# A change to a kernel

A Trainium2 kernel in raw Bass. Each change is traced through the code before it is run; then its result is given, and at the end why.

## The inputs

From the reference program:

~~~python
D_MODEL = 1024
BATCH = 1
SEQ = 1024
DEPTH = 1
DEC_BATCH = 8
DEC_SEQ = 1
PAST_LEN = 1024
PAGE_SIZE = 128
HEAD_DIM = 64
N_HEADS = D_MODEL // HEAD_DIM
N_KV_HEADS = 4
ROT_DIM = HEAD_DIM // 4
ROPE_THETA = 500000.0
IDX_HEADS = 8
IDX_DIM = 64
TOPK_MAX = 256
Q_BLOCK = 128
SSM_HEAD_DIM = 64
SSM_HEADS = D_MODEL // SSM_HEAD_DIM
D_INNER = SSM_HEADS * SSM_HEAD_DIM
SSM_GROUPS = 4
D_STATE = 128
CONV_W = 4
CONV_DIM = D_INNER + 2 * SSM_GROUPS * D_STATE
SSD_CHUNK = 128
D_FF = 4 * D_MODEL
EPS = 1e-6
ATTN_W = N_HEADS * HEAD_DIM
KV_W = N_KV_HEADS * HEAD_DIM
IN_WIDTHS = (ATTN_W, KV_W, KV_W, IDX_HEADS * IDX_DIM, IDX_DIM, IDX_HEADS, D_INNER, CONV_DIM, SSM_HEADS, D_MODEL, D_MODEL)
D_IN_PROJ = ATTN_W + 2 * KV_W + IDX_HEADS * IDX_DIM + IDX_DIM + IDX_HEADS + D_INNER + CONV_DIM + SSM_HEADS + 2 * D_MODEL
kernel_name = "dsa_ssd_gated_hybrid_decode_step"
~~~

The reference program's inputs, by name, type and shape:

~~~text
x_prompt: float32 [1, 1024, 1024]
x_sample: float32 [8, 1, 1024]
cache_k: float32 [1, 80, 128, 4, 64]
cache_v: float32 [1, 80, 128, 4, 64]
cache_idx_k: float32 [1, 80, 128, 64]
state_conv: float32 [1, 8, 3, 2048]
state_ssm: float32 [1, 8, 16, 64, 128]
page_table: int32 [8, 8]
c_prompt: float32 [1, 1024]
c_sample: float32 [8, 1024]
w_ada: float32 [1, 1024, 6144]
b_ada: float32 [1, 6144]
norm1_w: float32 [1, 1024]
w_in: float32 [1, 1024, 7256]
conv_w: float32 [1, 4, 2048]
conv_b: float32 [1, 2048]
dt_bias: float32 [1, 16]
a_log: float32 [1, 16]
d_skip: float32 [1, 16]
ssm_norm_w: float32 [1, 1024]
w_out: float32 [1, 1024, 1024]
norm2_w: float32 [1, 1024]
w_up: float32 [1, 1024, 4096]
w_down: float32 [1, 4096, 1024]
final_norm_w: float32 [1024]
~~~

## The kernel

This version passes the check below. Parts that the changes do not touch are left out, as marked.

~~~python
from contextlib import ExitStack
import concourse.bass as bass
from concourse import mybir
from concourse.alu_op_type import AluOpType as ALU
F32 = mybir.dt.float32
F32R = mybir.dt.float32r
I32 = mybir.dt.int32
ACT = mybir.ActivationFunctionType
AX = mybir.AxisListType.X
P = 128
D = 1024
T = 1024
NB = 8
TT = T + NB
W3 = TT // 3
KT = D // P
NT = T // P
# ... lines 18 to 27 left out
K_ID, K_ONE, K_HALF, K_LE, K_GT, K_DIAG, K_GE, K_COS, K_SIN = 0, 128, 256, 384, 512, 640, 768, 896, 896 + TT
# ... lines 29 to 48 left out
def program(nc, x_prompt, x_sample, cache_k, cache_v, cache_idx_k, state_conv, state_ssm, page_table,
# ... lines 50 to 54 left out
    with ExitStack() as ctx:
        def sem(name):
            return ctx.enter_context(nc.semaphore(name))
        def sb(name, shape, dt=F32, where=ctx):
            return where.enter_context(nc.sbuf_tensor(name, shape, dt))
        d_x = nc.dram_tensor("scr_x", (KT, P, TT), F32).ap()
        d_q = nc.dram_tensor("scr_q", (KT, P, TT), F32).ap()
        d_z = nc.dram_tensor("scr_z", (KT, P, TT), F32).ap()
        d_g = nc.dram_tensor("scr_g", (2 * KT, P, TT), F32).ap()
        d_c = nc.dram_tensor("scr_c", (2 * KT, P, TT), F32).ap()
        pj = ctx.enter_context(nc.psum_tensor("pj", [P, 2, 3, 512], F32))
        px = ctx.enter_context(nc.psum_tensor("px", [P, 2, 512], F32))
        pjf = [pj[:, s].rearrange("p a b -> p (a b)") for s in range(2)]
        pxf = px[:].rearrange("p a b -> p (a b)")
        cst = sb("cst", [P, K_END])
        ident, ones, halves = cst[:, K_ID:K_ID + P], cst[:, K_ONE:K_ONE + P], cst[:, K_HALF:K_HALF + P]
# ... lines 71 to 106 left out
        s_natd = [sem("s_natd0"), sem("s_natd1")]
        s_is, s_ir, s_ia = sem("s_is"), sem("s_ir"), sem("s_ia")
        s_out = sem("s_out")
        n_out = [0]
        def store(eng, dst, src):
            eng.dma_start(dst, src).then_inc(s_out, 16)
# ... lines 113 to 156 left out
        def split_block(pool, parts, kt, hs, link):
# ... lines 158 to 165 left out
            for n, (a, c0, c1) in enumerate(parts):
                ins = pool.tensor_tensor(wlo[:, hs, 0:kt, c0:c1], a, whi[:, hs, 0:kt, c0:c1].bitcast(F32), ALU.subtract)
# ... lines 168 to 175 left out
        def products(pe, hs, kt, ahi, alo):
            for n in range(3):
                c = slice(n * W3, n * W3 + W3)
                for k in range(kt):
                    for m, (w, a) in enumerate(((whi, ahi), (whi, alo), (wlo, ahi))):
                        ins = pe.matmul(pj[:, hs, n, 0:W3], w[:, hs, k], a[:, k, c],
                                        start=(k == 0 and m == 0), stop=(k == kt - 1 and m == 2))
            ins.then_inc(s_mm, 1)
        def first_products(pe, ahi, alo, ready):
            for k in range(KT):
                ready(k)
                for hs in range(2):
                    for n in range(3):
                        c = slice(n * W3, n * W3 + W3)
                        for m, (w, a) in enumerate(((whi, ahi), (whi, alo), (wlo, ahi))):
                            ins = pe.matmul(pj[:, hs, n, 0:W3], w[:, hs, k], a[:, k, c],
# ... lines 192 to 200 left out
        prod = [pj[:, s, :, 0:W3] for s in range(2)]
# ... lines 202 to 225 left out
            m8 = sb("m8", [P, 8], F32, A)
            dtx = sb("dtx", [P, 4, (NT + 1) * 16], F32, A)
            scn = E[0:24].rearrange("p a b -> p (a b)")[:, 0:2 * D]
            crow = ROT[0:9, 0:D]
            mod_rows = O[0:9, 0, 0:512]
            xin = O[:, :, 0:D]
            crst = E[0:11].rearrange("p a b -> p (a b)")[:, 0:2 * D]
        with ExitStack() as Bs:
            M = sb("M", [P, KT, TT], F32, Bs)
            gates = sb("gates", [P, 2, KT, NB], F32, Bs)
            k_hh = [w[:].rearrange("p u k n -> p u (k n)") for w in (whi, wlo)]
            k_lo = sb("k_lo", [P, 2, T], F32R, Bs)
            with ExitStack() as B1:
                xb = sb("xb", [P, 2, 16, P], F32, B1)
                zc, gc = (raw[:, s].rearrange("p (s k t) -> p s k t", s=2, k=KT) for s in range(2))
                dtc = sb("dtc", [P, 2, 16], F32, B1)
                dac = sb("dac", [P, 2, 16], F32, B1)
                ex = sb("ex", [P, 48], F32, B1)
                xdt = sb("xdt", [P, 16, 64], F32, B1)
                xw = sb("xw", [P, 16, 64], F32, B1)
                Bn = sb("Bn", [P, 4, P], F32, B1)
                cbm = sb("cbm", [P, 4, P], F32, B1)
                SM = sb("SM", [P, 2, 4, P], F32, B1)
                Lx = sb("Lx", [P, 2, 4, P], F32, B1)
                ML = sb("ML", [P, 2, 4, P], F32, B1)
                ST = sb("ST", [P, D], F32, B1)[:]
                yn = sb("yn", [P, D], F32, B1)[:]
                gg = sb("gg", [P, 2, KT, P], F32, B1)[:]
# ... lines 254 to 260 stand in the diff
                Pr = sb("Pr", [P, 2, D], F32, B2)
                PT = sb("PT", [P, 2, D], F32, B2)
                an = sb("an", [P, D], F32, B2)
                mx = sb("mx", [P, P], F32, B2)
# ... lines 265 to 270 stand in the diff
                sg = sb("sg", [P, 4, KT, NB], F32, B3)
                scol = sb("scol", [P, 8], F32, B3)
                qz = sb("qz", [P, NB * 2 * P + 272], F32, B3)
                iqz = sb("iqz", [64, NB * 64 + 72], F32, B3)
                bwt = sb("bwt", [8, 64], F32, B3)[:]
                m8b = sb("m8b", [P, 8], F32, B3)
                bwz = sb("bwz", [64, 8], F32, B3)
                sS, sP = sb("sS", [P, L], F32, B3)[:], sb("sP", [P, L], F32, B3)[:]
                sT = sb("sT", [P, 9, P], F32, B3)
                vrow = sb("vrow", [1, NB, 256], F32, B3)[:]
            with ExitStack() as B4:
                S0 = sb("S0", [P, 2, KT, P], F32, B4)
                S1 = sb("S1", [P, 2, KT, P], F32, B4)
                S2 = sb("S2", [P, 2, KT, P], F32, B4)
                S3 = sb("S3", [P, KT, P], F32, B4)
                BX = sb("BX", [P, 8, 64], F32, B4)
                sq4 = sb("sq4", [P, 12, KT, NB], F32, B4)
                dT = sb("dT", [16, 2, NB], F32, B4)
        R.close()
        with ExitStack() as C:
            ahi = sb("ahi", [P, KT, TT], F32R, C)
            RC = sb("RC", [P, TT], F32, C)
            tmp8 = sb("tmp8", [P, 2, NB], F32, C)
            zero = sb("zero", [P, P], F32, C)[:]
            sb("room", [P, REGION + TT - (KT * TT + TT + 2 * NB + P)], F32, C)
            sb("keep_M", [P, KT, TT], F32, C)
            u_hi = sb("u_hi", [P, 2, 2, TT], F32R, C)
            alo = sb("alo", [P, KT, TT], F32R, C)
# ... lines 299 to 308 left out
        def norm_sums(pe, sq, n):
            for k in range(KT):
                pe.wait_ge(s_sq, 8 * n + k + 1)
                for c in range(3):
                    ins = pe.matmul(pj[:, 1, c, 0:W3], ones, sq[:, k % 2, c * W3:(c + 1) * W3],
# ... lines 314 to 330 left out
        def norm_hi(act, dst, hi, n):
            for k in range(KT):
                act.wait_ge(s_h, 2 * (8 * n + k) + 2)
                act.activation(hi[:, k], dst[:, k % 2, 0:TT], ACT.Copy).then_inc(s_hh, 1)
        def norm_lo(pool, dst, hi, lo, n):
            for k in range(KT):
                pool.wait_ge(s_hh, 8 * n + k + 1)
                pool.tensor_tensor(lo[:, k], dst[:, k % 2, 0:TT], hi[:, k].bitcast(F32), ALU.subtract).then_inc(s_hl, 1)
# ... lines 339 to 407 left out
        def pe_phase_a(pe):
            pe.wait_ge(s_cst, 16)
            pe.wait_ge(s_csil, 1)
            for k in range(KT):
                ins = pe.transpose(px[:, 0, k * 9:k * 9 + 9], crow[:, k * P:k * P + P], ident[0:9, 0:9])
            pe.wait_ge(s_par, 16 * N_PAR)
            pe.transpose(px[:, 0, 72:168], rows[:], ident[0:96, 0:96])
            pe.transpose(px[:, 0, 168:232], rowb[:], ident[0:64, 0:64])
            for m in range(16):
                ins = pe.transpose(px[:, 1, m * 24:m * 24 + 24], scn[:, m * P:m * P + P], ident[0:24, 0:24])
            ins.then_inc(s_ptr, 1)
            for t in range(NT + 1):
# ... lines 420 to 423 left out
                for k in range(KT):
                    ins = pe.transpose(pjf[t % 2][:, k * P:k * P + w], xin[0:w, t % 2, k * P:k * P + P], ident[0:w, 0:w])
# ... lines 426 to 429 left out
            with pe.Fori(0, N_ADA // 2) as i:
                for s in range(2):
                    pe.wait_ge(s_raw[s], i * 16 + 16)
                    v = raw[:, s].rearrange("p (k n) -> p k n", k=KT)
                    for k in range(KT):
                        ins = pe.matmul(pj[0:9, 0, s, 0:256], cT[:, k], v[:, k], start=(k == 0), stop=(k == KT - 1))
                    ins.then_inc(s_ada, 1)
                for s in range(2):
                    pe.wait_ge(s_arow, i * 2 + (s + 1))
                    for b in range(2):
                        ins = pe.matmul(px[:, 0, bass.ds(i * 36 + (s * 18 + b * 9), 9)],
                                        mod_rows[:, s * 256 + b * P:s * 256 + b * P + P], ident[0:9, 0:9], start=True, stop=True)
# ... lines 442 to 448 left out
            for t in range(NT + 1):
# ... lines 450 to 453 left out
                for j in range(2):
                    pe.transpose(o[0:w, j * P:j * P + P], kT[:, j, t * P:t * P + w], ident)
                    pe.transpose(o[0:w, 256 + j * P:256 + j * P + P], vT[:, j, t * P:t * P + w], ident)
                pe.transpose(o[0:w, 512:576], ikT[0:64, t * P:t * P + w], ident[0:64, 0:64])
                pe.transpose(o[0:w, 576:624], mT[0:48, t * P:t * P + w], ident[0:48, 0:48]).then_inc(s_tr, 1)
# ... lines 459 to 472 left out
            for m in range(16):
                if m % 8 == 0:
                    o = pjf[m // 8]
                ins = pe.transpose(o[0:11, (m % 8) * P:(m % 8) * P + P], xraw[:, m], ident)
# ... lines 477 to 479 left out
        def act_phase_a(act, link):
            act.wait_ge(s_crow, 32)
            act.activation(crow, crow, ACT.Silu).then_inc(s_csil, 1)
            for t in range(NT + 1):
                w = P if t < NT else NB
                act.wait_ge(s_xt, t + 1)
                act.activation(xT[:, :, t * P:t * P + w], pjf[t % 2][:, 0:D].rearrange("p (k t) -> p k t", k=KT)[:, :, 0:w],
                               ACT.Copy).then_inc(s_xe, 1)
# ... lines 488 to 493 left out
            with act.Fori(0, N_ADA // 2) as i:
                for s in range(2):
                    act.wait_ge(s_ada, i * 2 + (s + 1))
                    act.activation(mod_rows[:, s * 256:s * 256 + 256], pj[0:9, 0, s, 0:256], ACT.Copy).then_inc(s_arow, 1)
# ... lines 498 to 505 left out
            def rope_in(b, r):
# ... lines 507 to 510 left out
                act.activation(three(E[:, s]), prod[s], ACT.Copy).then_inc(s_ev, 1)
            r = 0
            act.wait_ge(s_ss, 8)
            for b in range(10):
# ... lines 515 to 517 left out
                else:
                    act.wait_ge(s_mm, b + 1)
                    if b < 8:
                        act.wait_ge(s_xs, 16)
                        act.activation(three(vT[:, b - 6]), prod[b % 2], ACT.Copy).then_inc(s_ev, 1)
                    else:
                        act.activation(three(mT[:]), prod[b % 2], ACT.Copy).then_inc(s_ev, 1)
            for t in range(NT + 1):
                w, s = (P if t < NT else NB), t % 2
                act.wait_ge(s_tr, t + 1)
                if t >= 2:
                    act.wait_ge(s_natd[s], 48 * (t // 2))
                    act.wait_ge(s_nat, 2 * t - 2)
                act.activation(nst[0:w, s, 0:512], pjf[s][0:w, 0:512], ACT.Copy).then_inc(s_te, 1)
                act.activation(nst[0:w, s, 512:624], pjf[s][0:w, 512:624], ACT.Copy).then_inc(s_te, 1)
# ... lines 533 to 540 left out
                for dst, src in zip(outs, (nst[0:w, s, 0:256], nst[0:w, s, 256:512], nst[0:w, s, 512:576])):
                    act.dma_start(dst, src).then_inc(s_natd[s], 16)
# ... lines 543 to 576 left out
            def conv_out(m):
# ... lines 578 to 580 left out
                link(act.activation(convS[:, m], E[:, s, T:TT], ACT.Copy))
                put(s, d_c[m], E[:, s])
            for m in range(16):
# ... lines 584 to 588 left out
                link(act.activation(three(O[:, s, 3:3 + TT]), prod[s], ACT.Copy))
# ... lines 590 to 597 left out
            for j in range(2):
                link(act.activation(crst[:, j * 512:j * 512 + 512].rearrange("r (u a d) -> r a u d", u=2, a=4),
                                    pjf[0][0:11, j * 512:j * 512 + 512].rearrange("r (a u d) -> r a u d", u=2, a=4), ACT.Copy))
            link(act.activation(crst[:, D:2 * D], pjf[1][0:11, 0:D], ACT.Copy))
# ... lines 602 to 604 left out
            act.wait_ge(s_out, 48)
            return gates_at
        def dve_phase_a(dve, link):
            dve.wait_ge(s_ptr, 1)
            dve.tensor_copy(cT[:], px[:, 0, 0:72].rearrange("p (k c) -> p k c", k=KT)).then_inc(s_pte, 1)
            dve.tensor_copy(par[:], px[:, 0, 72:168]).then_inc(s_pte, 1)
            dve.tensor_copy(taps[:], px[:, 0, 168:232]).then_inc(s_pte, 1)
            dve.tensor_copy(scT[:], px[:, 1, 0:384].rearrange("p (m c) -> p m c", m=16)).then_inc(s_pte, 1)
# ... lines 613 to 616 left out
            link(dve.tensor_tensor(modT[:], px[:, 0, 0:432].rearrange("p (m c) -> p m c", m=48),
# ... lines 618 to 652 left out
            dve.sem_inc(s_dtx, 1)
# ... lines 654 to 670 left out
            dve.wait_ge(s_natd[0], 48 * 5)
            dve.wait_ge(s_natd[1], 48 * 4)
# ... lines 673 to 724 left out
        SD = {n: sem("ssd_" + n) for n in (
            "dtc", "cum", "ex", "xt", "xdt", "bn", "xw", "cb", "cbm", "mask", "seg", "decay", "ml", "y", "yo", "dst",
            "yn", "st", "yt", "xd", "g", "sq", "ss", "rt", "gcw", "done", "stt", "ste")}
# ... lines 728 to 732 left out
        def sp_ssd(sp):
            c3, z3, g3 = (d.rearrange("m p t -> p m t") for d in (d_c, d_z, d_g))
            def load(s, c0):
                sp.dma_start(xb[:, s], c3[:, :, bass.ds(c0, P)]).then_inc(s_cin[s], 16)
                sp.dma_start(zc[:, s], z3[:, :, bass.ds(c0, P)]).then_inc(s_cin[s], 16)
                sp.dma_start(gc[:, s], g3[:, KT:2 * KT, bass.ds(c0, P)]).then_inc(s_cin[s], 16)
# ... lines 739 to 742 left out
            sp.wait_ge(s_out, 48)
# ... lines 744 to 750 left out
        def chunks(eng, chunk, link=None, per=0):
# ... lines 752 to 762 left out
        def pe_ssd(pe):
            def squares(at, j):
                if j == 0:
                    pe.wait_ge(SD["sq"], at(1, 0))
                for a in range(4):
                    ins = pe.matmul(px[:, 0, j * P:j * P + P], halves, xD[:, 4 * j + a], start=(a == 0), stop=(a == 3))
                if j == 1:
                    ins.then_inc(SD["ss"], 1)
            def chunk(at, s, i, later):
# ... lines 772 to 774 left out
                for m in range(KT):
                    pe.transpose(pjf[0][:, m * P:m * P + P], xb[:, s, m], ident)
                for g in range(4):
                    ins = pe.transpose(pj[:, 0, 2, g * P:g * P + P], xb[:, s, 8 + g], ident)
                ins.then_inc(SD["xt"], 1)
                for g in range(4):
                    ins = pe.matmul(pj[:, 1, 2, g * P:g * P + P], xb[:, s, 8 + g], xb[:, s, 12 + g], start=True, stop=True)
# ... lines 782 to 785 left out
                for n, m in enumerate((le, gt, ones)):
                    ins = pe.matmul(px[:, 1, 16 * n:16 * n + 16], m, dac[:, s], start=True, stop=True)
                ins.then_inc(SD["cum"], 1)
                for g in range(5):
                    if g < 4:
# ... lines 791 to 797 left out
                        for h in range(4):
                            ins = pe.matmul(pj[:, g % 2, 2, h * P:h * P + P], SM[:, g % 2, h], le, start=True, stop=True)
# ... lines 800 to 824 left out
                for m in range(KT):
                    ins = pe.transpose(pjf[0][:, m * P:m * P + P], yn[:, m * P:m * P + P], ident)
                ins.then_inc(SD["yt"], 1)
            pe.wait_ge(s_out, 48)
# ... lines 829 to 833 left out
            for m in range(KT):
                ins = pe.transpose(pjf[0][:, m * P:m * P + P], ST[:, m * P:m * P + P], ident)
            ins.then_inc(SD["stt"], 1)
        def act_ssd(act, link):
            act_keys(act)
            def root(at, first=False):
                act.wait_ge(SD["ss"], at(1, 0))
                if not first:
                    act.wait_ge(SD["done"], at(1, -1))
                act.activation(rt[:], px[:, 0, 0:256].rearrange("p (j t) -> p j t", j=2), ACT.Sqrt, bias=eps[:],
                               scale=1.0 / 256).then_inc(SD["rt"], 1)
            def chunk(at, s, i, later):
                act.wait_ge(SD["xt"], at(1, 1))
                act.activation(Bn[:], pj[:, 0, 2].rearrange("p (g n) -> p g n", g=4), ACT.Copy).then_inc(SD["bn"], 1)
                act.wait_ge(SD["cum"], at(1, 1))
                act.activation(ex[:], px[:, 1, 0:48], ACT.Exp).then_inc(SD["ex"], 1)
                for g in range(4):
# ... lines 851 to 853 left out
                    act.activation(Lx[:, g % 2], pj[:, g % 2, 2].rearrange("p (h n) -> p h n", h=4), ACT.Exp
# ... lines 855 to 863 left out
            act.activation(yn[:], pjf[0][:, 0:D], ACT.Copy).then_inc(SD["ste"], 1)
            act.wait_ge(SD["ste"], 1)
            store(act, ssm_prompt[0, 0].rearrange("(m h) p n -> (h p) m n", m=KT), yn[:].rearrange("p (m n) -> p m n", m=KT))
            act.wait_ge(s_out, 64)
# ... lines 868 to 889 left out
        def dve_ssd(dve, link):
# ... lines 891 to 897 left out
            def norm(at, s, cols):
# ... lines 899 to 904 left out
                ins.then_inc(SD["done"], 1)
# ... lines 906 to 909 left out
            def chunk(at, s, i, later):
# ... lines 911 to 917 left out
                dve.tensor_tensor(cbm[:], pj[:, 1, 2].rearrange("p (g n) -> p g n", g=4),
# ... lines 919 to 937 left out
                    ins = dve.tensor_tensor(in_blocks(yn, j), by_head(pjf[0], j),
                                            ex[:, 8 * j:8 * j + 8].rearrange("p (u a) -> p u a", u=2).unsqueeze(3).broadcast_to([P, 2, 4, 64]),
                                            ALU.mult)
                    link(ins)
                link(dve.tensor_tensor(in_blocks(yn, 0), in_blocks(yn, 0), by_head(pjf[1], 0), ALU.add))
                dve.tensor_tensor(in_blocks(yn, 1), in_blocks(yn, 1), by_head(pjf[1], 1), ALU.add).then_inc(SD["yn"], 1)
                st3 = ST.rearrange("p (h d) -> p h d", d=64)
                link(dve.tensor_tensor(st3, st3, ex[:, 32:48].unsqueeze(2).broadcast_to([P, 16, 64]), ALU.mult))
                dve.wait_ge(SD["yt"], at(1, 1))
                dve.wait_ge(SD["xd"], at(1, 1))
                dve.tensor_tensor(gg[:, s], pjf[0][:, 0:D].rearrange("p (k t) -> p k t", k=KT), xD, ALU.add).then_inc(SD["yr"], 1)
                dve.wait_ge(SD["dst"], at(1, 1))
                dve.tensor_tensor(ST, ST, pxf, ALU.add).then_inc(SD["st"], 1)
                dve.wait_ge(SD["yr"], at(1, 1))
                dve.tensor_tensor(gg[:, s], gg[:, s], zc[:, s], ALU.mult).then_inc(SD["g"], 1)
            zero_turn = 0
            for s in range(2):
                dve.wait_ge(s_st[s], 16 * ST_ALL)
            dve.wait_ge(s_out, 48)
            link(dve.memset(ST[:], 0.0))
            steps(0, slice(0, 1))
            chunks(dve, chunk, link, 14)
            for c in (NT - 2, NT - 1):
                inverse(lambda n, k: (c + 2) * n + k)
                if c == NT - 2:
                    gate(lambda n, k: NT * n + k, 1)
                norm(lambda n, k: (c + 2) * n + k, c % 2, slice(c * P, c * P + P))
        SD["gn"], SD["yr"] = sem("ssd_gn"), sem("ssd_yr")
# ... lines 966 to 999 stand in the diff
            for j in range(2):
                for u in range(2):
                    for half in range(2):
                        act.activation(k_hh[j][64 * half:64 * half + 64, u], kT[64 * u:64 * u + 64, j, 0:T], ACT.Copy
                                       ).then_inc(AT["kh"], 1)
        def pool_keys(pool, link):
            for j in range(2):
                pool.wait_ge(AT["kh"], 4 * j + 4)
                for u in range(2):
                    p = slice(64 * u, 64 * u + 64)
                    pool.tensor_tensor(k_lo[p, j], kT[p, j, 0:T], k_hh[j][p, u].bitcast(F32), ALU.subtract).then_inc(AT["kl"], 1)
                    pool.wait_ge(AT["kl"], 2 * j + u + 1)
        def groups(t):
            return 1 if t < 4 else 2
        def count(n, g):
            return sum(1 for t, *_ in HEADS[:n] if groups(t) > g)
        def pe_att(pe):
            pe.wait_ge(SD["ste"], 1)
            pe.wait_ge(AT["kl"], 4)
            def score(n):
                t, m, j, u, h = HEADS[n]
                w, s, p = P * (t + 1), t % 2, slice(64 * u, 64 * u + 64)
                if n % 16 == 0:
                    pe.wait_ge(AT["q"], t + 1)
                if n >= 2:
                    pe.wait_ge(AT["m"], n - 1)
                for c in range(0, w, 512):
                    e = min(w, c + 512)
                    pe.matmul(pjf[n % 2][:, c:e], q_hl[:, s, u, m], k_hh[j][:, u, c:e], start=True, stop=False)
                    ins = pe.matmul(pjf[n % 2][:, c:e], q_hl[p, s, u, m], k_lo[p, j, c:e], start=False, stop=True)
                ins.then_inc(AT["s"], 1)
            def turn(n):
                t = HEADS[n][0]
                pe.wait_ge(AT["p"], n + 1)
                for g in range(groups(t)):
# ... lines 1035 to 1039 left out
                    for x in range(4 * g, min(4 * g + 4, t + 1)):
                        ins = pe.transpose(pj[:, g, 2, (x % 4) * P:(x % 4) * P + P], Pr[:, n % 2, x * P:x * P + P], ident)
# ... lines 1042 to 1044 left out
                if n % 8 == 0 and t:
                    pe.wait_ge(AT["n"], n // 8 - 1)
                for g in range(groups(t)):
                    pe.wait_ge(AT["c%d" % g], count(n, g) + 1)
                    for x in range(4 * g, min(4 * g + 4, t + 1)):
                        ins = pe.matmul(pxf[:, h * 64:h * 64 + 64], PT[:, n % 2, x * P:x * P + P],
                                        vn[:, x, (h // 4) * 64:(h // 4) * 64 + 64], start=(x == 0), stop=(x == t))
                ins.then_inc(AT["o"], 1)
            def outputs(f):
                j = f % 2
                pe.wait_ge(AT["n"], f + 1)
                if count(8 * f + 11, 1):
                    pe.wait_ge(AT["c1"], count(min(8 * f + 11, N_HEADS), 1))
                if f:
                    pe.wait_ge(AT["nr"], f)
                for m in range(4):
                    ins = pe.transpose(pj[:, 1, 2, m * P:m * P + P], an[:, (4 * j + m) * P:(4 * j + m) * P + P], ident)
                ins.then_inc(AT["nt"], 1)
            score(0)
            score(1)
            for n in range(N_HEADS + 3):
                if n + 2 < N_HEADS:
                    score(n + 2)
                if n < N_HEADS:
                    turn(n)
                if 1 <= n <= N_HEADS:
                    values(n - 1)
                if n >= 10 and n % 8 == 2:
# ... lines 1073 to 1078 stand in the diff
                    act.wait_ge(AT["nm"], n + 1)
                    if n >= 2:
                        act.wait_ge(AT["t"], count(n - 1, 0) + count(n - 1, 1))
                    act.activation(Pr[:, n % 2, 0:w], Sm[:, n % 2, 0:w], ACT.Exp, bias=nm[:, n:n + 1], scale=ATT_SCALE,
                                   accum_out=sm[:, n:n + 1]).then_inc(AT["p"], 1)
                if n >= 2:
                    second(act, n - 2)
        def second(act, n):
            t = HEADS[n][0]
            if groups(t) == 2:
                act.wait_ge(AT["t"], count(n + 1, 0) + count(n + 1, 1))
                if n >= 2:
                    act.wait_ge(AT["o"], n - 1)
# ... lines 1092 to 1097 stand in the diff
                dve.wait_ge(AT["t"], count(n, 0) + count(n, 1) + 1)
                if n >= 2:
                    dve.wait_ge(AT["o"], n - 1)
                dve.tensor_copy(PT[:, n % 2, 0:w], pj[:, 0, 2, 0:w]).then_inc(AT["c0"], 1)
            def normalize(f):
                t, j = f // 2, f % 2
                c = slice(8 * f, 8 * f + 8)
                dve.wait_ge(AT["p"], 8 * f + 8)
                link(dve.reciprocal(ri[:, c], sm[:, c]))
                dve.wait_ge(AT["o"], 8 * f + 8)
                if f >= 2:
                    dve.wait_ge(AT["nt"], f - 1)
                r = ri[:, c].rearrange("p (a u) -> p u a", u=2)
                dve.tensor_tensor(in_blocks(an, j), by_head(pxf, j), r.unsqueeze(3).broadcast_to([P, 2, 4, 64]), ALU.mult
                                  ).then_inc(AT["n"], 1)
            def gate(f):
# ... lines 1114 to 1120 stand in the diff
            for n in range(N_HEADS + 6):
                if n < N_HEADS:
                    t = HEADS[n][0]
                    w = P * (t + 1)
                    dve.wait_ge(AT["s"], n + 1)
                    if n >= 2:
                        dve.wait_ge(AT["p"], n - 1)
                    dve.tensor_tensor_reduce(out=Sm[:, n % 2, 0:w], in0=pjf[n % 2][:, 0:w], in1=isc[:, off(t):off(t + 1)],
                                             scale=1.0, scalar=-3.0e38, op0=ALU.add, op1=ALU.max,
                                             accum_out=mx[:, n:n + 1]).then_inc(AT["m"], 1)
                    dve.wait_ge(AT["m"], n + 1)
                    dve.tensor_scalar(nm[:, n:n + 1], mx[:, n:n + 1], -ATT_SCALE, None, ALU.mult).then_inc(AT["nm"], 1)
                if n >= 13 and n % 8 == 5:
                    gate(n // 8 - 1)
                if 2 <= n < N_HEADS + 2:
                    first(n - 2)
                if n >= 11 and n % 8 == 3:
                    normalize(n // 8 - 1)
        s_pg = [sem("s_pg0"), sem("s_pg1")] + s_xin
        PG_BASE = (512, 512, 16 * 5, 16 * 4)
        page_slot = [v.rearrange("p (k c) -> p k c", k=8) for v in (raw[:, 0], raw[:, 1])] + [pg[:, 0], pg[:, 1]]
        idx_pages = raw[:].rearrange("p s (k c) -> p (s k) c", c=64)
        def slot_of(n):
            return (n + 2) % 4
        def pages_at(n):
            return PG_BASE[slot_of(n)] + 128 * (n // 4 + 1)
# ... lines 1147 to 1152 stand in the diff
                if n == 0:
                    eng.wait_ge(AT["mul"], 2 * NT)
                elif n in (2, 3):
                    eng.wait_ge(SA["it"], 4 * (n - 1))
                elif 4 <= n < 12:
                    eng.wait_ge(SA["kt"], n - 3)
                elif n >= 12:
                    eng.wait_ge(SA["o"], n - 11)
                for k in ks:
                    v = eng.value_load(pgt[0:1, b * 8 + k:b * 8 + k + 1], min_val=0, max_val=n_phys - 1)
                    eng.dma_start(page_slot[slot_of(n)][:, k], cache[0, bass.ds(v, 1)].rearrange("a s h d -> s (a h d)")
                                  ).then_inc(s_pg[slot_of(n)], 16)
        def sp_smp(sp):
            sp.wait_ge(s_pt, 16)
            for half in range(2):
                with sp.Fori(0, NB // 2) as i:
                    for k in range(8):
                        v = sp.value_load(pgt[0:1, bass.ds(i * 8 + (half * 32 + k), 1)], min_val=0, max_val=n_phys - 1)
                        sp.dma_start(idx_pages[:, bass.ds(i * 8 + (half * 32 + k), 1)],
                                     cache_idx_k[0, bass.ds(v, 1)].rearrange("a s d -> s a d")).then_inc(s_pg[half], 16)
            sp.wait_ge(AT["mul"], 2 * NT)
            sp.wait_ge(s_natd[0], 48 * 5)
            sp.dma_start(vrow, v_sample[0, :, 0].rearrange("b h d -> b (h d)").unsqueeze(0)).then_inc(s_pt, 16)
            sp.dma_start(sg[:, 0], d_z.rearrange("m p t -> p m t")[:, :, T:TT]).then_inc(s_vec, 16)
            sp.dma_start(sg[:, 1], d_g.rearrange("m p t -> p m t")[:, 0:KT, T:TT]).then_inc(s_vec, 16)
            sp.dma_start(sg[:, 2], d_g.rearrange("m p t -> p m t")[:, KT:2 * KT, T:TT]).then_inc(s_vec, 16)
            page_loads(sp, range(0, 4), range(2 * NB))
        def pe_smp(pe):
            pe.wait_ge(AT["mul"], 2 * NT)
            for b in range(NB):
# ... lines 1183 to 1187 left out
                for k in range(8):
                    ins = pe.transpose(o[0:64, k * P:k * P + P], idx_pages[:, b * 8 + k], ident)
# ... lines 1190 to 1193 left out
            pe.transpose(px[0:64, 0, 0:8], bwt, ident[0:8, 0:8]).then_inc(SA["w"], 1)
            pe.wait_ge(SA["relu"], 1)
            pe.wait_ge(SA["wc"], 1)
            for c0, c1 in ((0, 512), (512, 1024), (1024, L)):
                ins = pe.matmul(pjf[1][0:8, c0:c1], bwz[:], sS[0:64, c0:c1], start=True, stop=True)
            ins.then_inc(SA["sc"], 1)
            pe.wait_ge(SA["scc"], 1)
            for b in range(NB):
                pe.wait_ge(s_pg[slot_of(b)], pages_at(b))
                for j in range(2):
                    if b:
                        pe.wait_ge(SA["k%d" % j], (1 + j) * b)
                    o = (pxf, pjf[1])[j]
                    for k in range(8):
                        ins = pe.transpose(o[:, k * P:k * P + P], page_slot[slot_of(b)][:, k, j * P:j * P + P], ident)
                ins.then_inc(SA["kt"], 1)
                if b:
                    key_scores(pe, b - 1)
            key_scores(pe, NB - 1)
            pe.wait_ge(SA["pick"], 1)
            for c0, c1 in ((0, 512), (512, 1024), (1024, L)):
                ins = pe.matmul(pjf[0][:, c0:c1], sel, sP[0:8, c0:c1], start=False, stop=True)
            ins.then_inc(SA["s"], 1)
            pe.wait_ge(SA["pn"], 1)
            for k in range(8):
                pe.transpose(pxf[:, k * P:k * P + P], sS[:, k * P:k * P + P], ident)
            pe.transpose(pj[0:1, 1, 0, 0:P], sS[:, T:L], ident).then_inc(SA["pt"], 1)
            pe.wait_ge(SA["ptc"], 2)
            pe.wait_ge(s_pt, 32)
# ... lines 1223 to 1235 stand in the diff
                pe.wait_ge(SA["iqz"], 1)
            for c0, c1 in ((0, 512), (512, 1024), (1024, L)):
                ins = pe.matmul(pjf[0][0:64, c0:c1], iqzf[:, b * 64:b * 64 + 64], kTb[0:64, b % 2, 0, c0:c1],
                                start=(b == 0), stop=(b == NB - 1))
            ins.then_inc(SA["is"], 1)
        def key_scores(pe, b):
            for j in range(2):
                pe.wait_ge(SA["k%d" % j], (1 + j) * (b + 1))
            for j in range(2):
                for c0, c1 in ((0, 512), (512, 1024), (1024, L)):
                    ins = pe.matmul(pjf[0][:, c0:c1], qzf[:, (2 * b + j) * P:(2 * b + j) * P + P], kTb[:, b % 2, j, c0:c1],
                                    start=(b == 0 and j == 0), stop=False)
            ins.then_inc(SA["is"], 1)
        def act_smp(act, link):
            ks = range(4, 8)
            act.wait_ge(s_pt, 16)
            page_loads(act, ks, range(0, 2))
            for b in range(NB):
                s = b % 2
                act.wait_ge(SA["it"], b + 1)
                if b % 4 == 3:
                    page_loads(act, ks, (2 + b // 4,))
                if b >= 2:
                    act.wait_ge(SA["is"], b - 1)
                act.activation(kTb[0:64, s, 0, 0:T], (pxf, pjf[1])[s][0:64, 0:T], ACT.Copy).then_inc(SA["ik"], 1)
                act.activation(kTb[0:64, s, 0, T:L], ikT[0:64, T + b:T + b + 1], ACT.Copy).then_inc(SA["ik"], 1)
            act.wait_ge(SA["is"], NB)
            act.activation(sS[0:64], pjf[0][0:64, 0:L], ACT.Relu, scale=IDX_SCALE).then_inc(SA["relu"], 1)
            act.wait_ge(SA["sc"], 1)
            act.activation(sP[0:8], pjf[1][0:8, 0:L], ACT.Copy).then_inc(SA["scc"], 1)
            for b in range(NB):
                act.wait_ge(SA["kt"], b + 1)
                page_loads(act, ks, (b + 4,))
                act.wait_ge(SA["is"], NB + max(b - 1, 0))
                act.activation(kTb[:, b % 2, 0, 0:T], pxf, ACT.Copy).then_inc(SA["k0"], 1)
                act.activation(kTb[:, b % 2, 1, 0:T], pjf[1][:, 0:T], ACT.Copy).then_inc(SA["k1"], 1)
                act.activation(kTb[:, b % 2, :, T:L], kT[:, :, T + b:T + b + 1], ACT.Copy).then_inc(SA["k1"], 1)
            act.wait_ge(SA["nm"], 1)
            act.activation(sS, pjf[0][:, 0:L], ACT.Exp, bias=scol[:, 1:2], scale=ATT_SCALE, accum_out=scol[:, 2:3]
                           ).then_inc(SA["p"], 1)
            act.wait_ge(SA["pt"], 1)
# ... lines 1277 to 1282 stand in the diff
            link(dve.memset(iqzf, 0.0))
            for j in range(2):
                for u in range(2):
                    at = j * P + 8 * j + 4 * u
                    link(dve.tensor_copy(qzf[64 * u:64 * u + 64, at:at + NB * 272].rearrange("p (b x) -> p b x", x=272)[:, :, 0:4],
                                         qs[64 * u:64 * u + 64, 4 * j:4 * j + 4].rearrange("p a b -> p b a")))
            link(dve.tensor_copy(iqzf[:, 0:NB * 72].rearrange("p (b x) -> p b x", x=72)[:, :, 0:8],
                                 iqs[:].rearrange("p h b -> p b h")))
            link(dve.tensor_tensor(bwt.rearrange("p (b h) -> p b h", h=8), misc[0:8, NT, 0:8].unsqueeze(1).broadcast_to([8, 8, 8]),
                                   ident[0:8, 0:8].unsqueeze(2).broadcast_to([8, 8, 8]), ALU.mult))
            dve.sem_inc(SA["iqz"], 1)
            dve.wait_ge(SA["w"], 1)
            dve.tensor_copy(bwz[:], px[0:64, 0, 0:8]).then_inc(SA["wc"], 1)
            dve.wait_ge(SA["scc"], 1)
            pick(dve, link, sP[0:8], m8b[0:8], 0, ROUNDS)
            dve.sem_inc(SA["pick"], 1)
            dve.wait_ge(SA["s"], 1)
            link(dve.tensor_reduce(scol[:, 0:1], pjf[0][:, 0:L], AX, ALU.max))
            dve.tensor_scalar(scol[:, 1:2], scol[:, 0:1], -ATT_SCALE, None, ALU.mult).then_inc(SA["nm"], 1)
# ... lines 1302 to 1308 stand in the diff
                    h = 8 * j + 4 * u
                    link(dve.tensor_copy(sg[p, 3, 4 * j:4 * j + 4], px[p, 0, j * P:j * P + P].rearrange("p (b h) -> p h b", h=16)[:, h:h + 4]))
            dve.wait_ge(s_vec, 96 + 48)
            link(dve.tensor_tensor(M[:, :, T:TT], sg[:, 3], sg[:, 1], ALU.mult))
            dve.tensor_copy(gates[:, 0:2], sg[:, 0:4:2]).then_inc(SA["att"], 1)
            dve.wait_ge(SA["att"], 1)
        s_s0 = [sem("s_s00"), sem("s_s01")]
        s_s1 = [sem("s_s10"), sem("s_s11")]
        SS = {n: sem("sss_" + n) for n in ("dt", "dtc", "e", "ec", "dec", "bx", "bc", "s1", "new", "y", "g", "sq", "ss", "rt", "m")}
        y8, dt8, dc8, xd8, g8, w8 = (sq4[:, n] for n in range(6))
        sq8, rt8 = sq4[:, 6], sq4[:, 7, 0:2]
        def sp_sss(sp):
            sp.wait_ge(SA["att"], 1)
            for b in range(NB):
                s = b % 2
                if b >= 2:
                    sp.wait_ge(SS["s1"], b - 1)
                for j in range(2):
                    for u in range(2):
                        h = 8 * j + 4 * u
                        sp.dma_start(S0[64 * u:64 * u + 64, s, 4 * j:4 * j + 4],
                                     state_ssm[0, b, h:h + 4].rearrange("a d n -> d a n")).then_inc(s_s0[s], 16)
        def pe_sss(pe):
            pe.wait_ge(SA["att"], 1)
            pe.transpose(px[0:16, 1, 0:8], dtn[0:8, NT], ident[0:8, 0:8])
            pe.transpose(px[0:16, 1, 8:16], dta[0:8, NT], ident[0:8, 0:8]).then_inc(SS["dt"], 1)
            pe.wait_ge(SS["dtc"], 1)
            for m in range(KT):
                ins = pe.matmul(px[:, 0, m * 16:m * 16 + 16], expand[:, m], dT[:].rearrange("h w b -> h (w b)"), start=True, stop=True)
            ins.then_inc(SS["e"], 1)
            for b in range(NB):
# ... lines 1340 to 1342 left out
                for w in range(4):
                    ins = pe.matmul(pj[:, b % 2, 0, w * P:w * P + P], BX[:, 2 * w:2 * w + 2].rearrange("p u d -> p (u d)"), ident,
# ... lines 1345 to 1347 left out
            for j in range(2):
                for a in range(4):
                    ins = pe.matmul(px[:, 1, j * 8:j * 8 + 8], halves, sq8[:, 4 * j + a], start=(a == 0), stop=(a == 3))
            ins.then_inc(SS["ss"], 1)
        def act_sss(act, link):
# ... lines 1353 to 1364 left out
            act.activation(rt8, px[:, 1, 0:16].rearrange("p (j b) -> p j b", j=2), ACT.Sqrt, bias=eps[:], scale=1.0 / 256
# ... lines 1366 to 1377 left out
        def dve_sss(dve, link):
            dve.wait_ge(SS["dt"], 1)
            dve.tensor_copy(dT[:], px[0:16, 1, 0:16].rearrange("p (w b) -> p w b", w=2)).then_inc(SS["dtc"], 1)
            dve.wait_ge(SS["e"], 1)
            e = px[:, 0, 0:P].rearrange("p (m w b) -> p m w b", m=KT, w=2)
# ... lines 1383 to 1390 left out
            for b in range(NB):
# ... lines 1392 to 1395 left out
                bc = pj[:, s, 0].rearrange("p (w j n) -> p w j n", w=2, j=2)
# ... lines 1397 to 1401 left out
                dve.sem_inc(SS["new"], 1)
# ... lines 1403 to 1498 left out
        def half_split(pool, src, kt, hs, link):
            link(pool.tensor_tensor(whi[:, hs, 0:kt], src, zero.unsqueeze(1).broadcast_to([P, kt, P]), ALU.add))
            pool.tensor_tensor(wlo[:, hs, 0:kt], src, whi[:, hs, 0:kt].bitcast(F32), ALU.subtract).then_inc(s_split, 1)
        def slices(eng, step, link, per=0):
# ... lines 1503 to 1510 left out
        def pe_mlp(pe):
# ... lines 1512 to 1545 left out
            for t in range(NT + 1):
# ... lines 1547 to 1549 left out
                for k in range(KT):
                    ins = pe.transpose(pjf[t % 2][0:w, k * P:k * P + P], x2T[:, k, t * P:t * P + w], ident)
                ins.then_inc(s_yt, 1)
        def act_mlp(act, link):
            act.wait_ge(SS["m"], 1)
            for k in range(KT):
                act.activation(ahi[:, k], M[:, k], ACT.Copy).then_inc(s_mh, 1)
# ... lines 1557 to 1560 left out
            def up(at, s, e):
# ... lines 1562 to 1566 left out
                for b in range(2):
                    act.wait_ge(s_sq2, at(2, 2 * e + b + 1))
                    act.activation(u_hi[:, s, b], OC[:, b], ACT.Copy).then_inc(s_uh, 1)
# ... lines 1570 to 1584 left out
        def dve_mlp(dve, link):
            dve.wait_ge(SS["m"], 1)
            for k in range(KT):
                dve.wait_ge(s_mh, k + 1)
                dve.tensor_tensor(alo[:, k], M[:, k], ahi[:, k].bitcast(F32), ALU.subtract).then_inc(s_ml, 1)
            dve.wait_ge(s_crow, 48)
            for m in range(KT):
# ... lines 1592 to 1597 left out
                dve.sem_inc(s_evd, 1)
# ... lines 1599 to 1602 left out
            def up(at, s, e):
# ... lines 1604 to 1606 left out
                for b in range(2):
                    dve.wait_ge(s_uh, at(2, 2 * e + b + 1))
                    dve.tensor_tensor(u_lo[:, s, b], OC[:, b], u_hi[:, s, b].bitcast(F32), ALU.subtract).then_inc(s_ul, 1)
            def down(at, block):
                for m in range(KT):
# ... lines 1612 to 1616 left out
                    dve.sem_inc(s_evd, 1)
# ... lines 1618 to 1657 left out
        def _(act):
# ... lines 1659 to 1665 left out
            act.wait_ge(s_out, n_out[0])
# ... lines 1667 to 1722 left out
~~~

## The check

Each version is built for the chip and then run in the instruction-level simulator with its race detector on. The run must end, and the outputs must be finite and agree with the reference within bounds. A version can fail by a data race, a semaphore race, a deadlock, NaN or inf, wrong values, a read of memory that it has not written, or a refusal by the build. The simulator fills memory that was never written with NaN and refuses most reads of bytes that still belong to an earlier tile. The race detector takes semaphore waits and drains, with what follows from them, as order. Queue order serves between TensorE's matmuls and transposes, except in the row-tile case below; on another engine it does not order a compute instruction's write after an earlier compute instruction's read, whatever the distance. It also counts as data races, when nothing orders them, two engines on one PSUM bank and 32-partition quadrant, reads included; two matmuls from different row tiles of one tiling mode into one bank and quadrant; and two Pool instructions in which different Q7 cores both read or both write the same 16 partitions, the cores being counted from each operand's start partition. A wait on an engine's compute instruction covers its earlier compute instructions. Most reads of SBUF or PSUM bytes last written under another tensor's name are refused, padding included.

## Change 1, to the kernel above

~~~diff
--- before.py
+++ after.py
@@ -254,7 +254,6 @@
                 xD = sb("xD", [P, KT, P], F32, B1)[:]
                 rt = sb("rt", [P, 2, P], F32, B1)
             with ExitStack() as B2:
-                qt = sb("qt", [P, 2, 2, KT, P], F32, B2)
                 q_hl = sb("q_hl", [P, 2, 2, KT, P], F32R, B2)
                 ga = sb("ga", [P, 2, KT, P], F32, B2)
                 Sm = sb("Sm", [P, 2, D], F32, B2)
@@ -265,6 +264,7 @@
                 nm = sb("nm", [P, P], F32, B2)
                 sm = sb("sm", [P, P], F32, B2)
                 ri = sb("ri", [P, P], F32, B2)
+                qt = [sb("qt%d" % s, [P, 2, KT, P], F32, B2) for s in (1, 0)][::-1]
             with ExitStack() as B3:
                 pg = sb("pg", [P, 2, 8, 256], F32, B3)
                 kTb = sb("kTb", [P, 2, 2, L], F32, B3)
@@ -966,34 +966,40 @@
         ST_ALL = 4 + 12 + 8
         HEADS = [(t, 4 * j + a, j, u, 8 * j + 4 * u + a) for t in range(NT) for j in range(2) for a in range(4) for u in range(2)]
         s_q = [sem("s_q0"), sem("s_q1")]
+        s_ga = s_natd
         AT = {n: sem("att_" + n) for n in ("kh", "kl", "q", "s", "m", "nm", "p", "t", "c0", "c1", "o", "n", "nt", "nr", "mul")}
         N_HEADS = len(HEADS)
+        GA_BASE = (48 * 5, 48 * 4)
         def sp_att(sp):
             q3, g3 = d_q.rearrange("m p t -> p m t"), d_g.rearrange("m p t -> p m t")
-            sp.wait_ge(SD["done"], NT)
-            sp.wait_ge(s_out, 64)
             for t in range(NT):
+                if t == 1:
+                    sp.wait_ge(SD["done"], NT)
+                    sp.wait_ge(s_out, 64)
                 if t >= 2:
                     sp.wait_ge(AT["q"], t - 1)
                 for u in range(2):
                     for half in range(2):
-                        sp.dma_start(qt[64 * half:64 * half + 64, t % 2, u], q3[64 * u:64 * u + 64, :, t * P:t * P + P]
+                        sp.dma_start(qt[t % 2][64 * half:64 * half + 64, u], q3[64 * u:64 * u + 64, :, t * P:t * P + P]
                                      ).then_inc(s_q[t % 2], 16)
                 if t >= 2:
                     sp.wait_ge(AT["mul"], 2 * (t - 1))
-                sp.dma_start(ga[:, t % 2], g3[:, 0:KT, t * P:t * P + P]).then_inc(s_q[t % 2], 16)
+                if t:
+                    for x in ((0, 1) if t == 1 else (t,)):
+                        sp.dma_start(ga[:, x % 2], g3[:, 0:KT, x * P:x * P + P]).then_inc(s_ga[x % 2], 16)
         def pool_att(pool, link):
             pool.wait_ge(SD["done"], NT)
             pool.wait_ge(SD["ste"], 1)
-            for t in range(NT):
+            pool.wait_ge(AT["q"], 1)
+            for t in range(1, NT):
                 s = t % 2
-                pool.wait_ge(s_q[s], 80 * (t // 2 + 1))
+                pool.wait_ge(s_q[s], 64 * (t // 2 + 1))
                 if t >= 2:
                     pool.wait_ge(AT["s"], 16 * (t - 1))
-                link(pool.tensor_copy(q_hl[:, s], qt[:, s]))
+                link(pool.tensor_copy(q_hl[:, s], qt[s][:]))
                 for u in range(2):
                     low = slice(64 - 64 * u, P - 64 * u)
-                    link(pool.tensor_tensor(q_hl[low, s, u], qt[low, s, u], q_hl[low, s, u].bitcast(F32), ALU.subtract))
+                    link(pool.tensor_tensor(q_hl[low, s, u], qt[s][low, u], q_hl[low, s, u].bitcast(F32), ALU.subtract))
                 pool.sem_inc(AT["q"], 1)
         def act_keys(act):
             act.wait_ge(s_mm, B_OUT)
@@ -1073,6 +1079,9 @@
                     outputs(n // 8 - 1)
         def act_att(act, link):
             act.wait_ge(SD["ste"], 1)
+            act.wait_ge(SD["done"], NT)
+            act.wait_ge(s_q[0], 64)
+            act.activation(q_hl[:, 0], qt[0][:], ACT.Copy).then_inc(AT["kh"], 1)
             for n in range(N_HEADS + 2):
                 if n < N_HEADS:
                     w = P * (HEADS[n][0] + 1)
@@ -1092,6 +1101,11 @@
                 act.activation(PT[:, n % 2, 512:P * (t + 1)], pj[:, 1, 2, 0:P * (t + 1) - 512], ACT.Copy).then_inc(AT["c1"], 1)
         def dve_att(dve, link):
             dve.wait_ge(SD["done"], NT)
+            dve.wait_ge(AT["kh"], 9)
+            for u in range(2):
+                low = slice(64 - 64 * u, P - 64 * u)
+                link(dve.tensor_tensor(q_hl[low, 0, u], qt[0][low, u], q_hl[low, 0, u].bitcast(F32), ALU.subtract))
+            dve.sem_inc(AT["q"], 1)
             def first(n):
                 t = HEADS[n][0]
                 w = min(512, P * (t + 1))
@@ -1114,7 +1128,7 @@
                 t, j = f // 2, f % 2
                 g, c = ga[:, t % 2, 4 * j:4 * j + 4], slice(t * P, t * P + P)
                 dve.wait_ge(AT["nt"], f + 1)
-                dve.wait_ge(s_q[t % 2], 80 * (t // 2 + 1))
+                dve.wait_ge(s_ga[t % 2], GA_BASE[t % 2] + 16 * (t // 2 + 1))
                 dve.tensor_tensor(g, pj[:, 1, 2].rearrange("p (m t) -> p m t", m=4), g, ALU.mult).then_inc(AT["nr"], 1)
                 dve.wait_ge(AT["nr"], f + 1)
                 dve.tensor_tensor(M[:, 4 * j:4 * j + 4, c], M[:, 4 * j:4 * j + 4, c], g, ALU.add).then_inc(AT["mul"], 1)
@@ -1147,6 +1161,7 @@
         SA = {n: sem("smp_" + n) for n in ("iqz", "it", "ik", "is", "relu", "w", "wc", "sc", "scc", "pick",
                                            "kt", "k0", "k1", "s", "nm", "p", "pn", "pt", "ptc", "o", "att")}
         qzf, iqzf = qz[:], iqz[:]
+        heads_out = kTb[0:16].rearrange("p s j t -> p (s j t)")[:, 0:NB * 256].rearrange("p (b n) -> p b n", b=NB)
         def page_loads(eng, ks, ns):
             for n in ns:
                 cache, b = (cache_k if n < NB else cache_v), n % NB
@@ -1223,13 +1238,18 @@
             for b in range(NB):
                 n = NB + b
                 pe.wait_ge(s_pg[slot_of(n)], pages_at(n))
-                c = slice(b * 16, b * 16 + 16)
+                c, o = slice(b * 16, b * 16 + 16), head_rows(b)
+                for k in range(8):
+                    pe.matmul(o, sT[:, k, c], page_slot[slot_of(n)][:, k], start=(k == 0), stop=False)
+                pe.matmul(o, sT[0:1, 8, c], vrow[0:1, b], start=False, stop=True).then_inc(SA["o"], 1)
+            for b in range(NB):
+                pe.wait_ge(SA["ptc"], 2 + b // 2 + 1)
                 for j in range(2):
-                    o = px[:, 0, j * P + b * 16:j * P + b * 16 + 16]
-                    for k in range(8):
-                        pe.matmul(o, page_slot[slot_of(n)][:, k, j * P:j * P + P], sT[:, k, c], start=(k == 0), stop=False)
-                    ins = pe.matmul(o, vrow[0:1, b, j * P:j * P + P], sT[0:1, 8, c], start=False, stop=True)
-                ins.then_inc(SA["o"], 1)
+                    ins = pe.transpose(px[:, 0, j * P + b * 16:j * P + b * 16 + 16], heads_out[:, b, j * P:j * P + P], ident[0:16, 0:16])
+            ins.then_inc(SA["pt"], 1)
+        def head_rows(b):
+            g = b // 2
+            return pj[0:16, g // 3, g % 3, (b % 2) * 256:(b % 2) * 256 + 256]
         def idx_scores(pe, b):
             pe.wait_ge(SA["ik"], 2 * b + 2)
             if b == 0:
@@ -1277,6 +1297,10 @@
             act.activation(sT[:, 0:8], pxf.rearrange("p (k c) -> p k c", k=8), ACT.Copy).then_inc(SA["ptc"], 1)
             act.activation(sT[0:1, 8], pj[0:1, 1, 0, 0:P], ACT.Copy).then_inc(SA["ptc"], 1)
             page_loads(act, ks, range(12, 16))
+            for g in range(NB // 2):
+                act.wait_ge(SA["o"], 2 * g + 2)
+                act.activation(heads_out[:, 2 * g:2 * g + 2], pj[0:16, g // 3, g % 3].rearrange("p (b n) -> p b n", b=2), ACT.Copy
+                               ).then_inc(SA["ptc"], 1)
         def dve_smp(dve, link):
             dve.wait_ge(AT["mul"], 2 * NT)
             link(dve.memset(qzf, 0.0))
@@ -1302,7 +1326,7 @@
             dve.wait_ge(SA["p"], 1)
             link(dve.reciprocal(scol[:, 3:4], scol[:, 2:3]))
             dve.tensor_scalar(sS, sS, scol[:, 3:4], None, ALU.mult).then_inc(SA["pn"], 1)
-            dve.wait_ge(SA["o"], NB)
+            dve.wait_ge(SA["pt"], 2)
             for j in range(2):
                 for u in range(2):
                     p = slice(64 * u, 64 * u + 64)
~~~

### Trace

1. The hunks in order.
 - B2: `qt` [P,2,2,KT,P] becomes two tensors at the end of B2, qt1 first and then qt0. The list is reversed so `qt[0]` is qt0.
 - `s_ga = s_natd`, `GA_BASE`; `sp_att` starts t=0 without the SD/s_out waits, and ga loads move to natd.
 - `pool_att` runs t=1..7 with a new wait on q, and its threshold becomes 64.
 - `act_att` copies qt0 into q_hl[:,0] and increments kh. `dve_att` subtracts and increments q.
 - `gate` waits on s_ga.
 - `heads_out` is a view of kTb. `pe_smp` puts values in pj banks, then transposes to px. `act_smp` evacuates them. `dve_smp` waits pt 2 instead of o 8.

2. Layout, in floats per partition.
 - B1: xb 4096, dtc and dac 64, ex 48, xdt and xw 2048, Bn and cbm 1024, SM/Lx/ML 3072, ST and yn 2048, gg 2048, xD 1024, rt 256. The sum is 15728.
 - B2 now: q_hl 4096, ga 2048, Sm/Pr/PT 6144, an 1024, mx/nm/sm/ri 512, which is 13824. Then qt1 occupies 13824..15872 and qt0 15872..17920. The total is unchanged.
 - Does the early qt0 load hit a live SSD tensor? B1 ends at 15728 < 15872, so no.
 - Phase A tensors below that address were released before SSD. SP issues this load after all its chunk loads. The slot waits in lines 744-750 are left out, but reuse of two xb slots over eight chunks needs a consumer's progress, and DVE entered SSD only after `s_st` and `s_out` 48. The same chain covers the d_q stores.

3. Shifted neighbours: everything else in B2 moved down 4096 floats. Which new overlap could race?
 - q_hl[:,0] lies exactly on xb slot 0. ACT writes it after `act.wait_ge(SD["done"], NT)`, and the eighth done follows PE's last squares, behind all its xb transposes.
 - PT (10240..12288) and an (from 12288) cover yn (11376..12400), which the ssm store reads. ACT waited `s_out` 64 in act_ssd. DVE writes PT after AT t, which needs PE after AT p, which needs ACT. Ordered.
 - qt1 covers gg's tail, xD and rt; its load stands after `t == 1` with done NT and s_out 64. ga loads sit behind the same waits.

4. Query staging by count.
 - t=0: four DMAs give s_q[0]=64, and cover both halves and both u, so all of qt0 is written. ACT waits 64 and copies with kh: act_keys gave 2·2·2=8, so this is 9.
 - DVE waits kh 9, subtracts on partitions 64:128 (u=0) and 0:64 (u=1), both inputs starting in one quadrant, each linked, then q=1.
 - Can q be met by the wrong engine? Pool waits q≥1 before its first `sem_inc`, so q=2 always belongs to t=1.
 - t=2: SP waits q≥1 (ACT and DVE are past qt0) and s_q[0] reaches 128; pool waits 64·(1+1)=128 and AT s≥16 before rewriting q_hl[:,0]. t=7: SP waits q≥6, pool waits s_q[1] at 256. All agree.
 - Pool_keys' waits kh 4 and 8 are met by ACT's ordered increments, with the ninth later.

5. The shared natd semaphore.
 - Nine tiles give five DMA triples on slot 0 and four on slot 1: 240 and 192, equal to GA_BASE.
 - Could a ga increment meet a phase A wait? SP issues ga after SD done, which DVE produces after `dve.wait_ge(s_natd[0], 48 * 5)` and its partner. Not concurrent.
 - Gate t=0 wants 256, t=1 208, t=2 272, t=7 192+64=256. The ga load for t=2 waits mul≥2, so two loads never share a count in flight. The later `sp.wait_ge(s_natd[0], 48 * 5)` stands after mul 16, when the value is a settled 304.

6. Deadlock check: SP t=0 waits for nothing new; ACT needs done and s_q; DVE needs kh 9; PE, pool and SP then follow q. SP at t=2 needs mul 2, from gates whose ga loads were issued at t=1. No cycle appears.

7. Sample values: `pe.matmul(o, sT[:, k, c], page_slot[slot_of(n)][:, k]...)` has lhsT [128,16], rhs [128,256], out [16,256]. The last has K=1: [1,16] with [1,256].
 - head_rows: b 0,1 in bank (0,0); 2,3 in (0,1); 4,5 in (0,2); 6,7 in (1,0), at columns 0 or 256.
 - Does the odd b's `start=True` ruin the even half? The Trainium skill's PSUM page says that clears bits, not data; the even group is already complete, so its sums stay.
 - Earlier users: pjf[0] scores were read by DVE and by ACT's Exp before pn; the row in (1,0) was read by ACT before ptc 2, which PE waits for.

8. Evacuation: ACT waits o≥2g+2, so both halves of a bank are finished while PE writes another bank. The PSUM page's collision is per bank and quadrant, so this is clear.
 - heads_out is kTb[0:16], floats 0..2047, under kTb's own name. PE's key_scores readers precede SA s in program order, hence precede o.
 - ACT's page_loads 12..15 need o 1..4, from PE's b=0..3, which use pages 8..11 issued before. No circular wait.

9. Transposes: PE waits ptc 3,3,4,4,5,5,6,6 for b=0..7; ACT gives 3..6. Input [16,128] with ident[0:16,0:16] gives [128,16] at j·128+b·16 in px bank 0, last read before ptc 1. The layout equals the old one, so DVE's `(b h)` rearrange reads the right columns.
 - pt becomes 2 on the last transpose, behind all others; ACT's wait pt 1 precedes the ptc counts that lead to it. DVE then signals att, which also covers ACT's kTb writes before S0 is loaded.

10. Weighing: no fault was met. The riskiest new access is the early DMA into qt0 while SSD still runs; it closes on the allocation order `for s in (1, 0)`, leaving 144 floats above B1's end. The natd reuse closes on DVE's phase A waits. Some residue lies in left-out SP lines and any unseen use of natd. The forecast is a pass.

Verdict before the run: it passes the check (chance of passing: 88 in 100).

### Result

The version passed the check.

## Why change 1 passed

A near version failed with a semaphore race:

~~~text
SemaphoreRace: Pool (I-2350) increments semaphore 187:att_q from 1 to 2 and is not ordered after SP (I-268)'s wait for it >= 1, which can be met by DVE (I-13035) (incremented it to 1) and also by this update: on hardware the wait may pass after either.
~~~

From that version to this one:

~~~diff
--- before.py
+++ after.py
@@ -991,4 +991,5 @@
             pool.wait_ge(SD["done"], NT)
             pool.wait_ge(SD["ste"], 1)
+            pool.wait_ge(AT["q"], 1)
             for t in range(1, NT):
                 s = t % 2
~~~

The place that broke in the near version was `AT["q"]`, which now has two producers. DVE's `dve.sem_inc(AT["q"], 1)` announces block 0, and Pool's `pool.sem_inc(AT["q"], 1)` announces blocks 1 to 7.

Pool's block 1 needs only `s_q[1]` at 64 and the SSD waits. It needs nothing of ACT's copy or DVE's subtraction into `q_hl[:, 0]`. Without `pool.wait_ge(AT["q"], 1)`, either engine could therefore raise the count to 1.

The near version's message says this: SP's wait for >= 1 "can be met by DVE" and also by Pool's update. That SP wait is the t = 2 pass, `sp.wait_ge(AT["q"], t - 1)`, which frees `qt[0]` for reloading. Met by Pool, it could let the reload overtake ACT's and DVE's reads. PE's wait for `t + 1` = 1 is exposed in the same way. These consequences were not run.

The added line puts Pool's first increment after DVE's, so 1 always means block 0 and 2 always means block 1. Pool then counts on alone.

The check's text names a semaphore race as a failure, and the message gives the rule: a wait must not be one that either of two unordered increments of different engines can meet. Two of the change's other risks can be counted in the printed lines: `GA_BASE` is 240 and 192, and `qt[0]` starts 144 floats above B1's end.

On a chip. No chip run of this version is shown, and a pass in the simulator leaves that open.

The trace in hindsight. The forecast was right. Step 4 decided it: it asked whether the wrong engine could meet `AT["q"]` and closed that on Pool's wait before its first `sem_inc`, the very line the near version lacks. Step 2 rested on left-out lines for the chunk loads' slot waits and for the stores to d_q. The pass settles those doubts for the simulator, along with the residue step 10 left about unseen uses of `s_natd`. Step 10 ranked the early `qt[0]` load as riskiest, while the near run shows the shared count broke first.

To carry over. When a change moves the first round of a counted hand-off to another engine, check that the remaining producer's first increment is ordered after the new one's, or after every wait that counts on the new one's. Otherwise the waits for that first round can be met by either engine.
